# A change to a kernel

A Trainium2 kernel in Tile. Each change is traced through the code before it is run; then its result is given, and at the end why.

## The inputs

From the reference program:

~~~python
D_MODEL = 2048
BATCH = 1
SEQ = 256
DEPTH = 1
CTX_LEN = 256
GRID_W = 64
EPS = 1e-6
N_MOD = 6
D_MIX = D_MODEL
HY_W = D_MIX // 2
HY_GROUPS = 8
HY_ORDER = 2
HY_PROJ = (HY_ORDER + 1) * HY_W
HY_CONV = 3
HY_POS_EMB = 33
HY_FILT_H = 64
HY_TARGET = 1e-2
HY_FAST = 0.3
HY_SLOW = 1.5
SSD_W = D_MIX - HY_W
SSD_HEADDIM = 64
SSD_HEADS = SSD_W // SSD_HEADDIM
SSD_GROUPS = 2
SSD_HPG = SSD_HEADS // SSD_GROUPS
SSD_STATE = 128
SSD_CONV = 3
SSD_CHUNK = 128
SSD_XBC = SSD_W + 2 * SSD_GROUPS * SSD_STATE
SSD_DT = 2 * SSD_HEADS
PROJ_W = HY_PROJ + SSD_XBC + SSD_DT + SSD_W
D_FF = 4 * D_MODEL
kernel_name = 'hyena_ssd_parallel_prefix_dit'
_drawn_inputs = setup_inputs
def setup_inputs(seed: int = 0) -> dict:
    key = jax.random.key(seed)
    ks = jax.random.split(key, 32)
    def nrm(k, shape, scale):
        return scale * jax.random.normal(k, shape, jnp.float32)
    D = D_MODEL
    dt0 = jnp.exp(jax.random.uniform(ks[20], (DEPTH, 2, SSD_HEADS), jnp.float32, math.log(1e-3), math.log(1e-1)))
    return {
        'x': nrm(ks[0], (BATCH, SEQ, D), 1.0),
        'c': nrm(ks[1], (BATCH, D), 1.0),
        'ctx': nrm(ks[2], (BATCH, CTX_LEN, D), 1.0),
        'c_ctx': nrm(ks[3], (D,), 1.0),
        'w_ada': nrm(ks[4], (DEPTH, D, N_MOD * D), 0.5 * D ** -0.5),
        'b_ada': nrm(ks[5], (DEPTH, N_MOD * D), 0.02),
        'norm1_w': 1.0 + nrm(ks[6], (DEPTH, D), 0.05),
        'w_in': nrm(ks[7], (DEPTH, D, PROJ_W), D ** -0.5),
        'hy_conv_w': nrm(ks[8], (DEPTH, HY_CONV, HY_PROJ), HY_CONV ** -0.5),
        'hy_conv_b': nrm(ks[9], (DEPTH, HY_PROJ), 0.02),
        'filt_w1': nrm(ks[10], (DEPTH, HY_POS_EMB, HY_FILT_H), HY_POS_EMB ** -0.5),
        'filt_b1': nrm(ks[11], (DEPTH, HY_FILT_H), 0.1),
        'filt_freq': 1.0 + nrm(ks[12], (DEPTH, HY_FILT_H), 0.1),
        'filt_w2': nrm(ks[13], (DEPTH, HY_FILT_H, HY_FILT_H), HY_FILT_H ** -0.5),
        'filt_b2': nrm(ks[14], (DEPTH, HY_FILT_H), 0.1),
        'filt_w3': nrm(ks[15], (DEPTH, HY_FILT_H, HY_ORDER * 2 * HY_W), HY_FILT_H ** -0.5),
        'hy_bias': nrm(ks[16], (DEPTH, HY_ORDER, HY_W), 0.1),
        'hy_norm_w': 1.0 + nrm(ks[17], (DEPTH, HY_W), 0.05),
        'ssd_conv_w': nrm(ks[18], (DEPTH, SSD_CONV, SSD_XBC), SSD_CONV ** -0.5),
        'ssd_conv_b': nrm(ks[19], (DEPTH, SSD_XBC), 0.02),
        'dt_bias': dt0 + jnp.log(-jnp.expm1(-dt0)),
        'a_log': jnp.log(jax.random.uniform(ks[21], (DEPTH, 2, SSD_HEADS), jnp.float32, 1.0, 16.0)),
        'ssd_d': 1.0 + nrm(ks[22], (DEPTH, SSD_HEADS), 0.05),
        'ssd_norm_w': 1.0 + nrm(ks[23], (DEPTH, SSD_W), 0.05),
        'w_out': nrm(ks[24], (DEPTH, D_MIX, D), D_MIX ** -0.5),
        'norm2_w': 1.0 + nrm(ks[25], (DEPTH, D), 0.05),
        'w_mlp1': nrm(ks[26], (DEPTH, D, D_FF), D ** -0.5),
        'w_mlp2': nrm(ks[27], (DEPTH, D_FF, D), D_FF ** -0.5),
        'final_norm_w': 1.0 + nrm(ks[28], (D,), 0.05),
    }
def setup_inputs(seed=0):
    import zlib
    import numpy as np
    out = dict(_drawn_inputs(seed))
    spreads = {}
    factors = {'ctx': 6.777,
     'c_ctx': 7.991,
     'hy_conv_b': 3.814,
     'hy_norm_w': 5.451,
     'ssd_conv_b': 8.0,
     'ssd_d': 8.0,
     'ssd_norm_w': 5.447,
     'norm2_w': 4.285}
    for name, (base, spread) in spreads.items():
        noise = np.random.default_rng([zlib.crc32(name.encode()), seed]).standard_normal(out[name].shape)
        drawn = base * np.exp(spread * noise) if base else spread * noise
        out[name] = jnp.asarray(drawn.astype(out[name].dtype))
    for name, factor in factors.items():
        out[name] = (out[name] * factor).astype(out[name].dtype)
    return out
~~~

## The kernel

This version passes the check below.

~~~python
import math
import numpy as np
import concourse.bass as bass
import concourse.bacc as bacc
import concourse.tile as tile
from concourse import mybir
from concourse.bass_utils import run_bass_kernel_spmd
F32 = mybir.dt.float32
F32R = mybir.dt.float32r
AF = mybir.ActivationFunctionType
ALU = mybir.AluOpType
D = 2048
L = 256
KT = 16
EPS = 1e-6
MAGIC = 12582912.0
PC = {}
_off = 0
for _n, _w in (("bada", 96), ("n1w", 16), ("n2w", 16), ("fnw", 16), ("hcw", 72), ("hcb", 24), ("scw", 36),
               ("scb", 12), ("hyb", 16), ("hnw", 8), ("ssd", 8), ("snw", 8), ("c", 16), ("cc", 16)):
    PC[_n] = (_off, _w)
    _off += _w
NPC = _off
CS = {}
_off = 0
for _n, _w in (("ident", 128), ("ones", 128), ("tle", 128), ("tge", 128), ("ugt", 128), ("ult", 128),
               ("fc", 256), ("fs", 256), ("gc", 256), ("gs", 256), ("sel4", 4), ("sel2", 4), ("sel64", 32),
               ("strip", 63)):
    CS[_n] = (_off, _w)
    _off += _w
NCS = _off
def shape_constants():
    a = np.zeros((128, NCS), np.float64)
    def put(name, v):
        o, w = CS[name]
        a[:v.shape[0], o:o + w] = v
    i = np.arange(128)
    put("ident", np.eye(128))
    put("ones", np.ones((128, 128)))
    put("tle", i[:, None] <= i[None, :])
    put("tge", i[:, None] >= i[None, :])
    put("ugt", i[:, None] > i[None, :])
    put("ult", i[:, None] < i[None, :])
    w = 2 * np.pi * (i + 0.5) / 512
    n = 2 * i[None, :] + np.arange(2)[:, None]
    ang = n[:, :, None] * w[None, None, :]
    put("fc", np.concatenate([np.cos(ang[0]), np.cos(ang[1])], axis=1))
    put("fs", np.concatenate([np.sin(ang[0]), np.sin(ang[1])], axis=1))
    put("gc", np.concatenate([np.cos(ang[0]).T, np.cos(ang[1]).T], axis=1) / 256)
    put("gs", np.concatenate([np.sin(ang[0]).T, np.sin(ang[1]).T], axis=1) / 256)
    s4 = np.zeros((128, 4))
    for v, r in enumerate((0, 32, 1, 33)):
        s4[r, v] = 1
        s4[r + 64, v] = 1
    put("sel4", s4)
    s2 = np.zeros((128, 4))
    for j in range(4):
        s2[32 * j, j] = 1
    put("sel2", s2)
    s6 = np.zeros((128, 32))
    for r in range(64):
        s6[r, r % 32] = 1
    put("sel64", s6)
    st = np.zeros((128, 63))
    st[:, 31] = 1
    put("strip", st)
    cst = a.astype(np.float32)
    f32 = np.float32
    t = np.linspace(0.0, 1.0, L, dtype=f32)
    wv = (f32(2.0 * math.pi) * np.arange(L, dtype=f32) / f32(L)).astype(f32)
    f = np.linspace(1e-4, 15, 16, dtype=f32)
    fw = (f[None, :] * wv[:, None]).astype(f32).astype(np.float64)
    feats = np.concatenate([t[:, None], np.cos(fw), -np.sin(fw)], axis=1)
    order = np.concatenate([np.arange(0, L, 2), np.arange(1, L, 2)])
    featsT = np.ascontiguousarray(feats[order].T.astype(f32))
    dl = np.abs(np.linspace(math.log(1e-2) / 1.5, math.log(1e-2) / 0.3, 1024, dtype=f32)).astype(np.float64)
    env = np.exp(-t.astype(np.float64)[:, None] * dl[None, :])[order]
    env = np.ascontiguousarray(env.reshape(2, 128, 1024).astype(f32))
    return cst, featsT, env
NB4 = 21
BOOST = 400
ADA = (1, 0, 0, 0)
AR = (2, 2, 2, 2, 200)
def build(tc, A, out, mark=lambda s: None):
    nc = tc.nc
    V, S, G, T = nc.vector, nc.scalar, nc.gpsimd, nc.tensor
    pools = []
    def pool(**kw):
        p = tc.tile_pool(**kw)
        pools.append(p)
        return p.__enter__()
    cn = pool(name="cn", bufs=1)
    wp = pool(name="wp", bufs=1)
    bp = pool(name="bp", bufs=1)
    tp = pool(name="tp", bufs=1)
    pp = pool(name="pp", bufs=1, space=bass.MemoryType.PSUM)
    def mk(p, name, cols, bufs, dt=F32):
        def f(d=dt):
            return p.tile([128, cols], d, name=name, tag=name, bufs=bufs)
        return f
    raw = mk(wp, "raw", 2048, 3)
    hl = mk(wp, "hl", 1024, 6, F32R)
    ra = mk(wp, "ra", 1024, 2)
    b4 = mk(bp, "b4", 1024, NB4)
    t2 = mk(tp, "t2", 512, 8)
    t1 = mk(tp, "t1", 256, 4)
    g1 = mk(tp, "g1", 256, 3)
    psum = mk(pp, "ps", 512, 4)
    pgemm = mk(pp, "pg", 512, 3)
    pada = mk(pp, "pa", 512, 1)
    xc = [bp.tile([128, 1024], F32, name=f"xc{i}") for i in range(8)]
    def mm(o, l, r, start, stop):
        T.matmul(o, l, r, start=start, stop=stop)
    def split(src, cols=1024):
        h, l = hl(), hl()
        with tc.high_priority(BOOST):
            S.copy(h[:, :cols], src)
            V.tensor_sub(l[:, :cols], src, h[:, :cols])
        return h, l
    def b4split(src):
        hi, lo = b4(F32R), b4(F32R)
        S.copy(hi, src)
        V.tensor_sub(lo, src, hi)
        return hi, lo
    def sl4(tiles, i):
        return tiles[i // 4][:, 256 * (i % 4):256 * (i % 4) + 256]
    mark('parameters and constants')
    pc = cn.tile([128, NPC], F32, name="pc")
    nc.sync.dma_start(pc, A["pcols"])
    fpt = b4()
    fp = fpt[0:64, 0:131]
    ft = fpt[0:33, 256:512]
    nc.sync.dma_start(fp[0:33, 0:64], A["filt_w1"])
    nc.sync.dma_start(fp[:, 64:131], A["filtp"])
    nc.sync.dma_start(ft, A["featsT"])
    cst = cn.tile([128, NCS], F32, name="cst")
    nc.sync.dma_start(cst, A["cst"])
    rep = cn.tile([128, 64], F32, name="rep")
    nc.sync.dma_start(rep, A["rep"])
    fw3 = []
    for i in range(4):
        fw3.append(b4())
        nc.sync.dma_start(fw3[i][0:64], A["filt_w3"][:, 1024 * i:1024 * i + 1024])
    env = []
    for par in range(2):
        env.append(b4())
        nc.sync.dma_start(env[par], A["env"][par])
    xq, cq = xc[0:4], xc[4:8]
    for src, tiles in (("xT", xq), ("cT", cq)):
        for q in range(4):
            nc.sync.dma_start(tiles[q], A[src][:, 1024 * q:1024 * q + 1024])
    def P(name, i, n=1):
        o = PC[name][0] + i
        return pc[:, o:o + n]
    def C(name, lo=0, hi=None):
        o, w = CS[name]
        return cst[:, o + lo:o + (w if hi is None else hi)]
    mark('silu(c), silu(c_ctx) as stat')
    csT = cn.tile([128, KT, 32], F32, name="csT")
    G.memset(csT, 0.0)
    th = cn.tile([128, 32], F32, name="th")
    hc = cn.tile([128, 32], F32, name="hc")
    V.tensor_scalar(hc, P("c", 0, 32), 0.5, None, op0=ALU.mult)
    S.activation(th, P("c", 0, 32), AF.Tanh, scale=0.5)
    for j in range(2):
        V.scalar_tensor_tensor(csT[:, :, j], th[:, 16 * j:16 * j + 16], 1.0, hc[:, 16 * j:16 * j + 16],
                               op0=ALU.add, op1=ALU.mult)
    sw = cn.tile([128, 48], F32, name="sw")
    V.tensor_scalar(sw, pc[:, PC["scw"][0]:PC["scw"][0] + 48], 0.5, None, op0=ALU.mult)
    def rstd_of(ss, rows, n):
        v, s, r = t1()[:rows], t1()[:rows], t1()[:rows]
        V.tensor_scalar(v, ss, 1.0 / n, EPS, op0=ALU.mult, op1=ALU.add)
        S.activation(s, v, AF.Sqrt)
        V.reciprocal(r, s)
        V.tensor_mul(s, v, r)
        V.tensor_mul(s, s, r)
        V.tensor_scalar(s, s, -0.5, 1.5, op0=ALU.mult, op1=ALU.add)
        V.tensor_mul(r, r, s)
        return r
    def colsum(chunks, pt):
        ps = pt()
        V.memset(ps, 0.0) if len(chunks) < 4 else None
        n = len(chunks[0])
        for i in range(n):
            for j, ch in enumerate(chunks):
                mm(ps[32 * j:32 * j + 32, :], C("ones", 0, 32), ch[i], i == 0, i == n - 1)
        return columns(ps, pt)
    def columns(ps, pt, sel="sel2"):
        ev = tp.tile([128, 512], F32, name="ev", tag="ev", bufs=1) if pt is pada else t2()
        S.copy(ev, ps)
        po = pt()[:, :16]
        for m in range(4):
            mm(po[:, 4 * m:4 * m + 4], ev[:, 128 * m:128 * m + 128], C(sel), True, True)
        return po
    mark('hyena filters and their spec')
    def sine_layer(ps, bcol, o):
        u, k, r = t1()[0:64], t1()[0:64], t1()[0:64]
        V.tensor_scalar(u, ps, bcol, fp[:, 129:130], op0=ALU.add, op1=ALU.mult)
        V.tensor_scalar(k, u, 1.0 / (2 * math.pi), MAGIC, op0=ALU.mult, op1=ALU.add)
        V.tensor_scalar(k, k, MAGIC, None, op0=ALU.subtract)
        V.scalar_tensor_tensor(r, k, -6.28125, u, op0=ALU.mult, op1=ALU.add)
        V.scalar_tensor_tensor(r, k, -(2 * math.pi - 6.28125), r, op0=ALU.mult, op1=ALU.add)
        V.tensor_scalar(r, r, 3.1415925, -3.1415925, op0=ALU.min, op1=ALU.max)
        S.activation(o, r, AF.Sin)
    hdt = b4()
    hd1, hd2, hdb = [hdt[0:64, 256 * i:256 * i + 256] for i in range(3)]
    ps = psum()[0:64, 0:256]
    mm(ps, fp[0:33, 0:64], ft, True, True)
    sine_layer(ps, fp[:, 128:129], hd1)
    ps = psum()[0:64, 0:256]
    mm(ps, fp[:, 64:128], hd1, True, True)
    sine_layer(ps, fp[:, 130:131], hd2)
    V.tensor_copy(hdb, hd2)
    V.memset(hdb[:, 0:1], 0.0)
    def norm_in(tiles):
        acc = None
        for q in range(4):
            sq = b4()
            S.activation(sq, tiles[q], AF.Square)
            if acc is None:
                acc = sq
            else:
                G.tensor_add(acc, acc, sq)
        ps = pgemm()[:, :256]
        for k in range(4):
            mm(ps, C("ones"), acc[:, 256 * k:256 * k + 256], k == 0, k == 3)
        r = rstd_of(ps, 128, D)
        for q in range(4):
            v = tiles[q].rearrange("p (k t) -> p k t", k=4)
            V.tensor_mul(v, v, r.unsqueeze(1).broadcast_to([128, 4, 256]))
    KP, KM = {}, {}
    abst = [b4(), b4()]
    for o in range(2):
        norm_in((xq, cq)[o])
        for hf in range(2):
            fsl = slice(512 * hf, 512 * hf + 512)
            hs, hd = b4(), b4()
            am = abst[o][:, fsl]
            for par in range(2):
                psl = slice(512 * par, 512 * par + 512)
                tl = slice(128 * par, 128 * par + 128)
                pf, pb = psum(), psum()
                mm(pf, hd2[:, tl], fw3[2 * o][0:64, fsl], True, True)
                mm(pb, hdb[:, tl], fw3[2 * o + 1][0:64, fsl], True, True)
                a, b = t2(), t2()
                V.tensor_mul(a, pf, env[par][:, fsl])
                V.tensor_mul(b, pb, env[par][:, fsl])
                V.tensor_add(hs[:, psl], a, b)
                V.tensor_sub(hd[:, psl], a, b)
                for y in (a, b):
                    if par == 0 and y is a:
                        S.activation(am, y, AF.Abs)
                    else:
                        S.activation(y, y, AF.Abs)
                        G.tensor_add(am, am, y)
            kp, km = b4(), b4()
            KP[o, hf], KM[o, hf] = kp, km
            for half, (src, F) in enumerate(((hs, "fc"), (hd, "fs"))):
                pe, po = psum(), psum()
                mm(pe, C(F, 0, 128), src[:, 0:512], True, True)
                mm(po, C(F, 128, 256), src[:, 512:1024], True, True)
                e = t2()
                S.copy(e, po)
                V.tensor_add(kp[:, 512 * half:512 * half + 512], pe, e)
                V.tensor_sub(km[:, 512 * half:512 * half + 512], pe, e)
    rn = cn.tile([128, 16], F32, name="rn")
    ps = colsum([[abst[j // 2][:, 512 * (j % 2):512 * (j % 2) + 512]] for j in range(4)], psum)
    V.tensor_scalar(rn, ps.rearrange("p (m j) -> p j m", j=4), EPS, None, op0=ALU.add)
    V.reciprocal(rn, rn)
    mark('modulation, h, and the proje')
    modL = cn.tile([128, 2, KT], F32, name="modL")
    modC = cn.tile([128, 2, KT], F32, name="modC")
    hL_ = []
    NS = 10
    dacc = cn.tile([64, 512], F32, name="dacc")
    ut = {}
    def unit_acc(u):
        s = (u + 2) % 10
        if s // 2 not in ut:
            ut[s // 2] = (xc[0], xc[4])[s // 2] if s < 4 else b4()
        return ut[s // 2][:, 512 * (s % 2):512 * (s % 2) + 512]
    def ada_first(q):
        pa = pada()
        for k2 in range(8):
            w = raw()
            nc.sync.dma_start(w, A["ada1"][q, k2])
            for k in range(2):
                kt = 2 * k2 + k
                for ch in range(2):
                    j = 2 * k + ch
                    mm(pa[32 * j:32 * j + 32, :], csT[:, kt, :],
                       w[:, 1024 * k + 512 * ch:1024 * k + 512 * ch + 512], k2 == 0, k2 == 7)
            yield pa
    nxt = ada_first(0)
    for q in range(4):
        for pa in nxt:
            pass
        nxt = ada_first(q + 1) if q < 3 else iter(())
        po = columns(pa, pada, "sel4")
        sl = slice(4 * q, 4 * q + 4)
        pv = po.rearrange("p (m v) -> p v m", v=4)
        for v, mod in ((2, modC), (0, modL)):
            V.tensor_add(mod[:, 0, sl], pv[:, v], P("bada", 4 * q, 4))
            V.tensor_add(mod[:, 1, sl], pv[:, v + 1], P("bada", 16 + 4 * q, 4))
            V.scalar_tensor_tensor(mod[:, 1, sl], mod[:, 1, sl], 1.0, P("n1w", 4 * q, 4), op0=ALU.add, op1=ALU.mult)
        hq = {}
        for nm, tiles, mod in (("C", cq, modC), ("L", xq, modL)):
            x = tiles[q]
            for k in range(4):
                kt = 4 * q + k
                xs = x[:, 256 * k:256 * k + 256]
                V.tensor_scalar(xs, xs, mod[:, 1, kt:kt + 1], mod[:, 0, kt:kt + 1], op0=ALU.mult, op1=ALU.add)
            hq[nm] = b4split(x)
        hL_.append(hq["L"])
        for g in range(3):
            cols = 2048 if g < 2 else 1152
            w = raw()
            nc.sync.dma_start(w[:, :cols], A["wS"][q][:, 2048 * g:2048 * g + cols])
            for hf in range(2 if g < 2 else 1):
                wh, wl = split(w[:, 1024 * hf:1024 * hf + 1024])
                for uu in range(2):
                    u = 4 * g + 2 * hf + uu
                    ps = pgemm()
                    for ci, nm in enumerate("CL"):
                        hi, lo = hq[nm]
                        o = ps[:, 256 * ci:256 * ci + 256]
                        for k in range(4):
                            ws = slice(512 * uu + 128 * k, 512 * uu + 128 * k + 128)
                            rs = slice(256 * k, 256 * k + 256)
                            mm(o, wh[:, ws], hi[:, rs], k == 0, False)
                            mm(o, wh[:, ws], lo[:, rs], False, False)
                            mm(o, wl[:, ws], hi[:, rs], False, k == 3)
                    if q == 0:
                        S.copy(unit_acc(u), ps)
                    else:
                        V.tensor_add(unit_acc(u), ps, unit_acc(u))
            for _ in range(4):
                pa = next(nxt, None) or pa
            if g == 2:
                dh = tp.tile([128, 4, 128], F32R, name="dh", tag="dh", bufs=1)
                G.memset(dh.bitcast(F32), 0.0)
                dv = w[:, 1024:1152].rearrange("p (k c) -> p k c", k=4)
                S.copy(dh[:, :, 0:32], dv)
                V.tensor_sub(dh[:, :, 32:64], dv, dh[:, :, 0:32])
                ps = pgemm()
                for ci, nm in enumerate("CL"):
                    hi, lo = hq[nm]
                    o = ps[:, 256 * ci:256 * ci + 256]
                    for k in range(4):
                        rs = slice(256 * k, 256 * k + 256)
                        mm(o, dh[:, k], hi[:, rs], k == 0, False)
                        mm(o, dh[:, k], lo[:, rs], False, k == 3)
                if q == 0:
                    S.copy(dacc, ps[0:64])
                else:
                    V.tensor_add(dacc, ps[0:64], dacc)
    mark('a raw tile of 16 blocks of w')
    def gemm16(dram, blocks):
        w = raw()
        with tc.high_priority(BOOST):
            nc.sync.dma_start(w, dram)
        for hf in range(2):
            wh, wl = split(w[:, 1024 * hf:1024 * hf + 1024])
            for i in range(8):
                o, (hi, lo), st, sp = blocks[8 * hf + i]
                ws = slice(128 * i, 128 * i + 128)
                mm(o, wh[:, ws], hi, st, False)
                mm(o, wh[:, ws], lo, False, False)
                mm(o, wl[:, ws], hi, False, sp)
    def part(parts, k):
        hi, lo = parts[k // 4]
        s = slice(256 * (k % 4), 256 * (k % 4) + 256)
        return hi[:, s], lo[:, s]
    def unit(dram, parts):
        ps = pgemm()[:, :256]
        gemm16(dram, [(ps, part(parts, k), k == 0, k == 15) for k in range(16)])
        return ps
    mark('the other modulation vectors')
    modR = cn.tile([128, 4, KT], F32, name="modR")
    def finish(v, po, j0, nj):
        d = modR[:, v].rearrange("p (j m) -> p j m", j=4)[:, j0:j0 + nj]
        V.tensor_add(d, po.rearrange("p (m j) -> p j m", j=4)[:, 0:nj],
                     P("bada", 32 + 16 * v, 16).rearrange("p (j m) -> p j m", j=4)[:, j0:j0 + nj])
        if v == 2:
            V.scalar_tensor_tensor(d, d, 1.0, P("n2w", 0, 16).rearrange("p (j m) -> p j m", j=4)[:, j0:j0 + nj],
                                   op0=ALU.add, op1=ALU.mult)
    def ada_vector(v):
        for h in range(2):
            acc = b4()
            for kt in range(KT):
                w = ra()
                nc.sync.dma_start(w, A["ada2"][v, kt][:, 1024 * h:1024 * h + 1024])
                c = csT[:, kt, 0:1]
                if kt == 0:
                    V.tensor_scalar(acc, w, c, None, op0=ALU.mult)
                else:
                    V.scalar_tensor_tensor(acc, w, c, acc, op0=ALU.mult, op1=ALU.add)
                yield
            finish(v, colsum([[acc[:, 0:512]], [acc[:, 512:1024]]], pada), 2 * h, 2)
    def ada_tensor(v):
        ps = pada()
        for kt in range(KT):
            for h in range(2):
                w = ra()
                nc.sync.dma_start(w, A["ada2"][v, kt][:, 1024 * h:1024 * h + 1024])
                for j in range(2):
                    jj = 2 * h + j
                    mm(ps[32 * jj:32 * jj + 32, :], csT[:, kt, :], w[:, 512 * j:512 * j + 512], kt == 0, kt == 15)
                yield
        finish(v, columns(ps, pada), 0, 4)
    def ada_all():
        for v, e in enumerate(ADA):
            yield from (ada_tensor if e else ada_vector)(v)
    ada_it = ada_all()
    def ada(n):
        for _ in range(n):
            next(ada_it, None)
    mark('centred convolution of three')
    def taps(y, src, w0, w2, rw):
        a = y.rearrange("p (r t) -> p r t", t=rw)
        b = src.rearrange("p (r t) -> p r t", t=rw)
        V.scalar_tensor_tensor(a[:, :, 1:], b[:, :, :rw - 1], w0, a[:, :, 1:], op0=ALU.mult, op1=ALU.add)
        V.scalar_tensor_tensor(a[:, :, :rw - 1], b[:, :, 1:], w2, a[:, :, :rw - 1], op0=ALU.mult, op1=ALU.add)
    def conv_silu(u, acc, o=None):
        y, tt = t2(), t2()
        S.activation(y, acc, AF.Identity, bias=sw[:, 36 + u:37 + u], scale=sw[:, 12 + u:13 + u])
        w0, w2 = sw[:, u:u + 1], sw[:, 24 + u:25 + u]
        taps(y[:, :256], acc[:, :256], w0, w2, 256)
        taps(y[:, 256:], acc[:, 256:], w0, w2, 64)
        S.activation(tt, y, AF.Tanh)
        o = y if o is None else o
        V.scalar_tensor_tensor(o, tt, 1.0, y, op0=ALU.add, op1=ALU.mult)
        return o
    mark('dt of all four chunks, token')
    dtt = cn.tile([128, 4, 32], F32, name="dtt")
    da = cn.tile([128, 4, 32], F32, name="da")
    neg = cn.tile([128, 32], F32, name="neg")
    S.activation(neg, rep[:, 32:64], AF.Exp)
    ps = psum()[:, :128]
    for c in range(4):
        mm(ps[:, 32 * c:32 * c + 32], dacc[:, 128 * c:128 * c + 128], C("sel64")[0:64], True, True)
    spt = [t2(), t2()]
    v, e, s, u2 = [spt[0][:, 128 * i:128 * i + 128] for i in range(4)]
    pl = spt[1][:, 0:128]
    V.tensor_add(v.rearrange("p (c h) -> p c h", c=4), ps.rearrange("p (c h) -> p c h", c=4),
                 rep[:, 0:32].unsqueeze(1).broadcast_to([128, 4, 32]))
    S.activation(e, v, AF.Abs)
    S.activation(e, e, AF.Exp, scale=-1.0)
    V.tensor_scalar(s, e, 2.0, None, op0=ALU.add)
    V.reciprocal(s, s)
    V.tensor_mul(s, s, e)
    V.tensor_mul(u2, s, s)
    V.tensor_scalar(pl, u2, 2.0 / 17, 2.0 / 15, op0=ALU.mult, op1=ALU.add)
    for n in (13, 11, 9, 7, 5, 3, 1):
        V.tensor_mul(pl, pl, u2)
        V.tensor_scalar(pl, pl, 2.0 / n, None, op0=ALU.add)
    V.tensor_mul(pl, pl, s)
    dtf = dtt.rearrange("p c h -> p (c h)")
    V.scalar_tensor_tensor(dtf, v, 0.0, pl, op0=ALU.max, op1=ALU.add)
    V.scalar_tensor_tensor(da, dtt, -1.0, neg.unsqueeze(1).broadcast_to([128, 4, 32]), op0=ALU.mult, op1=ALU.mult)
    mark('decays: exp of sums of da, e')
    ps = psum()[:, :192]
    f, b = slice(0, 16), slice(16, 32)
    def dsum(col, n, terms):
        for i, (m, r) in enumerate(terms):
            mm(ps[:, col:col + n], C(m), r, i == 0, i == len(terms) - 1)
    dsum(0, 32, [("tle", da[:, 2:4, f])])
    dsum(32, 32, [("tge", da[:, 2:4, b])])
    dsum(64, 16, [("ugt", da[:, 2, f])])
    dsum(80, 16, [("ugt", da[:, 0, f]), ("ones", da[:, 1, f])])
    dsum(96, 16, [("ugt", da[:, 1, f])])
    dsum(112, 16, [("ult", da[:, 0, b])])
    dsum(128, 16, [("ult", da[:, 1, b]), ("ones", da[:, 0, b])])
    dsum(144, 16, [("ult", da[:, 3, b])])
    dsum(160, 16, [("ones", da[:, 2, f])])
    dsum(176, 16, [("ones", da[:, 3, b])])
    ex = cn.tile([128, 192], F32, name="ex")
    S.activation(ex, ps, AF.Exp)
    wst = cn.tile([128, 6, 16], F32, name="wst")
    V.tensor_mul(wst[:, 0], ex[:, 64:80], dtt[:, 2, f])
    V.tensor_mul(wst[:, 1:3], ex[:, 80:112].rearrange("p (c h) -> p c h", c=2), dtt[:, 0:2, f])
    V.tensor_mul(wst[:, 3:5], ex[:, 112:144].rearrange("p (c h) -> p c h", c=2), dtt[:, 0:2, b])
    V.tensor_mul(wst[:, 5], ex[:, 144:160], dtt[:, 3, b])
    mark('B of both streams, C of the ')
    BT = [b4(), b4()]
    for g in range(2):
        bt = conv_silu(8 + g, unit_acc(8 + g), BT[g][:, 0:512])
        ps = psum()
        for c in range(4):
            T.transpose(ps[:, 128 * c:128 * c + 128], bt[:, 128 * c:128 * c + 128], C("ident"))
        S.copy(BT[g][:, 512:1024], ps)
    CT = cn.tile([128, 512], F32, name="CT").rearrange("p (g t) -> p g t", g=2)
    for g in range(2):
        ps = unit(A["wL"][g], hL_)
        u = 10 + g
        y, tt = g1(), g1()
        S.activation(y, ps, AF.Identity, bias=sw[:, 36 + u:37 + u], scale=sw[:, 12 + u:13 + u])
        taps(y, ps, sw[:, u:u + 1], sw[:, 24 + u:25 + u], 64)
        S.activation(tt, y, AF.Tanh)
        V.scalar_tensor_tensor(CT[:, g], tt, 1.0, y, op0=ALU.add, op1=ALU.mult)
        ada(AR[0])
    CBf, CBb = [cn.tile([128, 512], F32, name=f"CB{i}") for i in range(2)]
    ps = psum()
    for c in range(2):
        for g in range(2):
            mm(ps[:, 256 * c + 128 * g:256 * c + 128 * g + 128],
               BT[g][:, 256 + 128 * c:384 + 128 * c], CT[:, g, 128 * c:128 * c + 128], True, True)
    pv = ps.rearrange("p (x l) -> p x l", x=4)
    for dst, m in ((CBf, "tle"), (CBb, "tge")):
        V.tensor_mul(dst.rearrange("p (x l) -> p x l", x=4), pv, C(m).unsqueeze(1).broadcast_to([128, 4, 128]))
    CBv = [x.rearrange("p (c g l) -> p c g l", c=2, g=2) for x in (CBf, CBb)]
    mark('the scan, two heads at a tim')
    yS = [xc[0], xc[4]]
    def scan_unit(i):
        g = i // 4
        h2 = slice(2 * i, 2 * i + 2)
        xs = conv_silu(i, unit_acc(i))
        E = []
        for d in range(2):
            R = t2()
            G.tensor_tensor(R.rearrange("p (c h l) -> p c h l", c=2, h=2),
                            C("tle" if d == 0 else "tge").unsqueeze(1).unsqueeze(1).broadcast_to([128, 2, 2, 128]),
                            da[:, 2:4, 16 * d + 2 * i:16 * d + 2 * i + 2].unsqueeze(3).broadcast_to([128, 2, 2, 128]),
                            op=ALU.mult)
            ps = psum()
            mm(ps, C("ugt" if d == 0 else "ult"), R, True, True)
            S.activation(R, ps, AF.Exp)
            for c in range(2):
                for h in range(2):
                    hs = slice(256 * c + 128 * h, 256 * c + 128 * h + 128)
                    dc = 16 * d + 2 * i + h
                    V.scalar_tensor_tensor(R[:, hs], R[:, hs], dtt[:, 2 + c, dc:dc + 1], CBv[d][:, c, g],
                                           op0=ALU.mult, op1=ALU.mult)
            E.append(R)
        V.tensor_add(E[0], E[0], E[1])
        Gt = E[0]
        pt = psum()
        for n, c in enumerate((2, 0, 1, 3)):
            T.transpose(pt[:, 128 * n:128 * n + 128], xs[:, 128 * c:128 * c + 128], C("ident"))
        xt = t1()
        S.copy(xt.rearrange("p (c f) -> p c f", c=2),
               pt.rearrange("p (c f) -> p c f", c=4)[:, 0::3])
        xw = [t2(), t2()]
        for d in range(2):
            V.tensor_mul(xw[d][:, 0:384].rearrange("p (c h f) -> p c h f", c=3, h=2),
                         pt[:, 128 * d:128 * d + 384].rearrange("p (c h f) -> p c h f", c=3, h=2),
                         wst[:, 3 * d:3 * d + 3, h2].unsqueeze(3).broadcast_to([128, 3, 2, 64]))
        pS = psum()
        Bt = BT[g][:, 512:1024]
        def st(col, terms):
            for n, (c, w) in enumerate(terms):
                mm(pS[:, col:col + 128], Bt[:, 128 * c:128 * c + 128], w, n == 0, n == len(terms) - 1)
        st(0, [(0, xw[0][:, 128:256]), (1, xw[0][:, 256:384])])
        st(384, [(0, xw[1][:, 0:128]), (1, xw[1][:, 128:256])])
        st(256, [(2, xw[0][:, 0:128])])
        st(128, [(3, xw[1][:, 256:384])])
        Sx = t2()
        pS2 = pS.rearrange("p (c f) -> p c f", c=4)
        S.copy(Sx.rearrange("p (c f) -> p c f", c=4)[:, 0::3], pS2[:, 0::3])
        for d, (src, add) in enumerate(((0, 256), (384, 128))):
            for h in range(2):
                o = slice(add + 64 * h, add + 64 * h + 64)
                V.scalar_tensor_tensor(Sx[:, o], Sx[:, src + 64 * h:src + 64 * h + 64],
                                       ex[:, 160 + 16 * d + 2 * i + h:161 + 16 * d + 2 * i + h], pS[:, o],
                                       op0=ALU.mult, op1=ALU.add)
        po = psum()
        yo = t2()
        for c in range(2):
            mm(po[:, 256 * c:256 * c + 256], CT[:, g, 128 * c:128 * c + 128], Sx[:, 256 * c:256 * c + 256], True, True)
            V.tensor_mul(yo[:, 256 * c:256 * c + 256].rearrange("p (d h f) -> p d h f", d=2, h=2),
                         po[:, 256 * c:256 * c + 256].rearrange("p (d h f) -> p d h f", d=2, h=2),
                         ex[:, 0:64].rearrange("p (d c h) -> p d c h", d=2, c=2)[:, :, c, h2]
                         .unsqueeze(3).broadcast_to([128, 2, 2, 64]))
        yp = psum()
        for c in range(2):
            o = yp[:, 128 * c:128 * c + 128]
            for d in range(2):
                mm(o, yo[:, 256 * c + 128 * d:256 * c + 128 * d + 128], C("ident"), d == 0, False)
            for h in range(2):
                mm(o[64 * h:64 * h + 64], xt[:, 128 * c + 64 * h:128 * c + 64 * h + 64],
                   Gt[:, 256 * c + 128 * h:256 * c + 128 * h + 128], False, True)
        V.scalar_tensor_tensor(sl4(yS, i), xs[:, 256:512], P("ssd", i), yp[:, 0:256], op0=ALU.mult, op1=ALU.add)
    def hy_unit(j, dst):
        ps = unit(A["wL"][2 + j], hL_)
        S.activation(dst, ps, AF.Identity, bias=P("hcb", j), scale=P("hcw", 24 + j))
        taps(dst, ps, P("hcw", j), P("hcw", 48 + j), 64)
    vT, x1, x2 = [xc[1], xc[5]], [xc[2], xc[6]], [xc[3], xc[7]]
    for i in range(8):
        scan_unit(i)
        for n in (2 * i, 2 * i + 1):
            hy_unit(n, sl4(vT if n < 8 else x1, n % 8))
            ada(AR[1])
    mark('long convolution of one orde')
    def long_conv(o, z, gate, filler):
        for hf in range(2):
            zt = b4()
            for par in range(2):
                ps = psum()
                for i in range(4):
                    T.transpose(ps[:, 128 * i:128 * i + 128],
                                z[hf].rearrange("p (k t r) -> p k t r", k=4, r=2)[:, i, :, par], C("ident"))
                S.copy(zt[:, 512 * par:512 * par + 512], ps)
            ZP, ZM = b4(), b4()
            for h, F in enumerate(("fc", "fs")):
                pe, po = psum(), psum()
                mm(pe, C(F, 0, 128), zt[:, 0:512], True, True)
                mm(po, C(F, 128, 256), zt[:, 512:1024], True, True)
                e = t2()
                S.copy(e, po)
                sl = slice(512 * h, 512 * h + 512)
                V.tensor_add(ZP[:, sl], pe, e)
                V.tensor_sub(ZM[:, sl], pe, e)
            filler()
            res = []
            for Z, K in ((ZP, KP[o, hf]), (ZM, KM[o, hf])):
                a, m = b4(), t2()
                V.tensor_mul(a[:, 0:512], Z[:, 0:512], K[:, 0:512])
                V.tensor_mul(m, Z[:, 512:1024], K[:, 512:1024])
                V.tensor_sub(a[:, 0:512], a[:, 0:512], m)
                m = t2()
                V.tensor_mul(a[:, 512:1024], Z[:, 0:512], K[:, 512:1024])
                V.tensor_mul(m, Z[:, 512:1024], K[:, 0:512])
                V.tensor_add(a[:, 512:1024], a[:, 512:1024], m)
                res.append(a)
            pev, pod = ZP, ZM
            V.tensor_add(pev, res[0], res[1])
            V.tensor_sub(pod, res[0], res[1])
            for i2 in range(2):
                ps = psum()
                for ii in range(2):
                    i = 2 * i2 + ii
                    for par, src in enumerate((pev, pod)):
                        oo = ps[:, 256 * ii + 128 * par:256 * ii + 128 * par + 128]
                        mm(oo, src[:, 128 * i:128 * i + 128], C("gc", 128 * par, 128 * par + 128), True, False)
                        mm(oo, src[:, 512 + 128 * i:512 + 128 * i + 128], C("gs", 128 * par, 128 * par + 128), False, True)
                for ii in range(2):
                    i = 4 * hf + 2 * i2 + ii
                    t = t1()
                    S.activation(t, ps[:, 256 * ii:256 * ii + 256], AF.Copy, scale=rn[:, 8 * o + i:8 * o + i + 1])
                    t = t.rearrange("p (r t) -> p r t", r=2)
                    zv = sl4(z, i).rearrange("p (t r) -> p r t", r=2)
                    gv = sl4(gate, i).rearrange("p (t r) -> p r t", r=2)
                    V.scalar_tensor_tensor(t, zv, P("hyb", 8 * o + i), t, op0=ALU.mult, op1=ALU.add)
                    V.tensor_mul(gv, gv, t)
            filler()
    def fill_x2():
        for _ in range(2):
            n = next(x2_it)
            hy_unit(16 + n, sl4(x2, n))
            ada(AR[2])
    x2_it = iter(range(8))
    long_conv(0, vT, x1, fill_x2)
    mark('gate, norm and split of the ')
    ySp = []
    z_it = iter(range(8))
    pz = []
    def z_unit():
        i = next(z_it)
        ps = unit(A["wL"][26 + i], hL_)
        tt, sq = g1(), g1()
        S.activation(tt, ps, AF.Tanh, scale=0.5)
        V.scalar_tensor_tensor(tt, tt, 1.0, ps, op0=ALU.add, op1=ALU.mult)
        yl = sl4(yS, i)
        V.scalar_tensor_tensor(yl, tt, 0.5, yl, op0=ALU.mult, op1=ALU.mult)
        S.activation(sq, yl, AF.Square)
        if i % 4 == 0:
            pz.append(pada()[:, :256])
        mm(pz[-1], C("ones"), sq, i % 4 == 0, i % 4 == 3)
        if i % 4 == 3:
            r = rstd_of(pz[-1], 128, 512)
            for k in range(i - 3, i + 1):
                V.scalar_tensor_tensor(sl4(yS, k), sl4(yS, k), P("snw", k), r, op0=ALU.mult, op1=ALU.mult)
            ySp.append(b4split(yS[i // 4]))
    def fill_z():
        z_unit()
        z_unit()
    long_conv(1, x1, x2, fill_z)
    mark('output projection and gated ')
    xr = []
    def wo_tile(phase, j, parts):
        pss = pgemm()
        if phase == 0 and j % 2 == 0:
            xr.append(b4())
            nc.sync.dma_start(xr[-1], A["xT"][:, 512 * j:512 * j + 1024])
        gemm16(A["wO"][phase, j], [(pss[:, 256 * (n // 8):256 * (n // 8) + 256], part(parts, n % 8), n % 8 == 0,
                                    n % 8 == 7) for n in range(16)])
        for n in range(2):
            i = 2 * j + n
            xl = sl4(xr, i)
            V.scalar_tensor_tensor(xl, pss[:, 256 * n:256 * n + 256], modR[:, 0, i:i + 1], xl, op0=ALU.mult, op1=ALU.add)
            if phase == 1:
                sumsq(i)
    ss = cn.tile([128, 256], F32, name="ss")
    def sumsq(i):
        if i == 0:
            S.activation(ss, sl4(xr, i), AF.Square)
        else:
            sq = g1()
            S.activation(sq, sl4(xr, i), AF.Square)
            V.tensor_add(ss, ss, sq)
    for j in range(2):
        ada(AR[3])
    ada(64 if not ADA[0] else 0)
    mark('norm and split of the long c')
    pn = pada()[0:32, 0:256]
    for i in range(8):
        sq = t1()
        S.activation(sq, sl4(x2, i), AF.Square)
        mm(pn, C("strip", 31 - i, 63 - i), sq, i == 0, i == 7)
    rh = rstd_of(pn, 32, 128)
    yHp = []
    for hf in range(2):
        for i4 in range(4):
            i = 4 * hf + i4
            ps = psum()[:, :256]
            mm(ps, C("ident", i, i + 1)[0:32].broadcast_to([32, 128]), rh, True, True)
            V.scalar_tensor_tensor(sl4(x2, i), sl4(x2, i), P("hnw", i), ps, op0=ALU.mult, op1=ALU.mult)
        yHp.append(b4split(x2[hf]))
    for phase in range(2):
        for j in range(8):
            wo_tile(phase, j, (ySp, yHp)[phase])
            ada(AR[3])
    ada(AR[4])
    def rstd_all():
        ps = psum()[:, :256]
        mm(ps, C("ones"), ss, True, True)
        return rstd_of(ps, 128, D)
    r = rstd_all()
    h2 = []
    for q in range(4):
        h = b4()
        for k in range(4):
            i = 4 * q + k
            hv = h[:, 256 * k:256 * k + 256]
            V.scalar_tensor_tensor(hv, sl4(xr, i), modR[:, 2, i:i + 1], r, op0=ALU.mult, op1=ALU.mult)
            S.activation(hv, hv, AF.Identity, bias=modR[:, 1, i:i + 1])
        h2.append(b4split(h))
    mark('MLP, 2048 hidden channels at')
    hid = {}
    def up(blk):
        for q in range(4):
            h = b4()
            for k in range(4):
                u = 4 * q + k
                ps = unit(A["w1"][16 * blk + u], h2)
                hv = h[:, 256 * k:256 * k + 256]
                S.activation(hv, ps, AF.Relu)
                V.tensor_mul(hv, hv, hv)
                ada(2)
            hid[blk, q] = b4split(h)
    def down(blk):
        parts = [hid[blk, q] for q in range(4)]
        for i in range(16):
            ps = unit(A["w2"][16 * blk + i], parts)
            xl = sl4(xr, i)
            V.scalar_tensor_tensor(xl, ps, modR[:, 3, i:i + 1], xl, op0=ALU.mult, op1=ALU.add)
            if blk == 3:
                sumsq(i)
    for blk in range(4):
        up(blk)
        if blk == 0:
            ada(200)
        down(blk)
    r = rstd_all()
    ov = out.rearrange("(k p) t -> p k t", p=128)
    for q in range(4):
        for k in range(4):
            i = 4 * q + k
            xl = sl4(xr, i)
            V.scalar_tensor_tensor(xl, xl, P("fnw", i), r, op0=ALU.mult, op1=ALU.mult)
        nc.sync.dma_start(ov[:, 4 * q:4 * q + 4, :], xr[q].rearrange("p (k t) -> p k t", k=4))
    for p in reversed(pools):
        p.__exit__(None, None, None)
def pack(inp):
    a = {k: np.asarray(v) for k, v in inp.items()}
    def col(v):
        return v.reshape(-1, 128).T
    def tok(x):
        return np.ascontiguousarray(x.T.reshape(16, 128, 256).transpose(1, 0, 2).reshape(128, 4096))
    def rep64(v):
        return np.broadcast_to(v[:, None], (v.shape[0], 64)).reshape(-1)
    r = {}
    r["xT"] = tok(a["x"][0])
    r["cT"] = tok(a["ctx"][0])
    cols = [col(a["b_ada"][0]), col(a["norm1_w"][0]), col(a["norm2_w"][0]), col(a["final_norm_w"]),
            col(a["hy_conv_w"][0].reshape(-1)), col(a["hy_conv_b"][0]), col(a["ssd_conv_w"][0].reshape(-1)),
            col(a["ssd_conv_b"][0]), col(a["hy_bias"][0].reshape(-1)), col(a["hy_norm_w"][0]),
            col(rep64(a["ssd_d"][0])), col(a["ssd_norm_w"][0]), col(a["c"][0]), col(a["c_ctx"])]
    r["pcols"] = np.ascontiguousarray(np.concatenate(cols, axis=1))
    rp = np.concatenate([a["dt_bias"][0].reshape(-1), a["a_log"][0].reshape(-1)])
    r["rep"] = np.ascontiguousarray(np.broadcast_to(rp[None, :], (128, 64)))
    r["cst"], r["featsT"], r["env"] = shape_constants()
    r["filt_w1"] = np.ascontiguousarray(a["filt_w1"][0])
    r["filtp"] = np.ascontiguousarray(np.concatenate(
        [a["filt_w2"][0], a["filt_b1"][0][:, None], a["filt_freq"][0][:, None], a["filt_b2"][0][:, None]], axis=1))
    r["filt_w3"] = np.ascontiguousarray(a["filt_w3"][0])
    wa = a["w_ada"][0]
    r["ada1"] = np.ascontiguousarray(
        wa[:, :4096].reshape(8, 2, 128, 2, 4, 512).transpose(4, 0, 2, 1, 3, 5).reshape(4, 8, 128, 2048))
    r["ada2"] = np.ascontiguousarray(wa[:, 4096:].reshape(16, 128, 4, 2048).transpose(2, 0, 1, 3))
    wi = a["w_in"][0]
    w4 = wi[:, 3072:4352].reshape(4, 4, 128, 10, 128).transpose(0, 2, 3, 1, 4).reshape(4, 128, 5120)
    wd = wi[:, 4608:4640].reshape(4, 4, 128, 32).transpose(0, 2, 1, 3).reshape(4, 128, 128)
    r["wS"] = np.ascontiguousarray(np.concatenate([w4, wd], axis=2))
    def units(w):
        k, n = w.shape
        return w.reshape(k // 128, 128, n // 128, 128).transpose(2, 1, 0, 3).reshape(n // 128, 128, k)
    r["wL"] = np.ascontiguousarray(np.concatenate(
        [units(wi[:, 4352:4608]), units(wi[:, 0:3072]), units(wi[:, 4640:5664])], axis=0))
    wo = a["w_out"][0]
    r["wO"] = np.ascontiguousarray(np.stack(
        [units(wo[lo:lo + 1024]).reshape(8, 2, 128, 1024).transpose(0, 2, 1, 3).reshape(8, 128, 2048)
         for lo in (1024, 0)]))
    r["w1"] = np.ascontiguousarray(units(a["w_mlp1"][0]))
    w2 = a["w_mlp2"][0]
    r["w2"] = np.ascontiguousarray(np.concatenate([units(w2[2048 * b:2048 * b + 2048]) for b in range(4)], axis=0))
    return r
def program(arrays, mark=None):
    nc = bacc.Bacc("TRN2", target_bir_lowering=False, num_devices=1,
                   dynamic_dma_scratch_size=1024)
    aps = {}
    for name, v in arrays.items():
        aps[name] = nc.dram_tensor(f"in_{name}_dram", v.shape, mybir.dt.from_np(v.dtype), kind="ExternalInput").ap()
    out = nc.dram_tensor("out_0_dram", (D, L), F32, kind="ExternalOutput").ap()
    with tile.TileContext(nc) as tc:
        build(tc, aps, out, *([] if mark is None else [lambda s: mark(nc, s)]))
    return nc
def kernel(**inputs):
    arrays = pack(inputs)
    nc = program(arrays)
    r = run_bass_kernel_spmd(nc, [{f"in_{k}_dram": v for k, v in arrays.items()}], core_ids=[0])
    y = r.results[0]["out_0_dram"]
    return np.ascontiguousarray(y.T).reshape(1, L, D)
~~~

## The check

Each version is built for the chip and then run in the instruction-level simulator with its race detector on. The run must end, and the outputs must be finite and agree with the reference within bounds. A version can fail by a data race, a semaphore race, a deadlock, NaN or inf, wrong values, a read of memory that it has not written, or a refusal by the build. The simulator fills memory that was never written with NaN and refuses most reads of bytes that still belong to an earlier tile. Tile gives a tile its slot at its first write; tiles of one tag take their slots in the order in which the code first writes them, while other ready work may be reordered; a deadlock over slots is found when the kernel is built.

## Change 1, to the kernel above

~~~diff
--- before.py
+++ after.py
@@ -79,8 +79,8 @@
     return cst, featsT, env
 NB4 = 21
 BOOST = 400
-ADA = (1, 0, 0, 0)
-AR = (2, 2, 2, 2, 200)
+ADA = (1, 1, 0, 0)
+AR = (3, 3, 3, 1, 2)
 def build(tc, A, out, mark=lambda s: None):
     nc = tc.nc
     V, S, G, T = nc.vector, nc.scalar, nc.gpsimd, nc.tensor
~~~

### Trace

1. The diff has two hunks' worth of constants.
 - `ADA` goes from (1,0,0,0) to (1,1,0,0). Modulation vector 1 moves from `ada_vector` (a `b4` accumulator) to `ada_tensor` (an open `pada` tile, PSUM tag "pa", bufs=1).
 - `AR` goes from (2,2,2,2,200) to (3,3,3,1,2). This changes how many generator steps run at each site, hence where `ra`, `b4`, `pa`, `ev` and `modR` are touched.

2. Steps per vector. `ada_tensor` yields inside `for h`, so 16*2 = 32. `ada_vector` also yields 2*16 = 32. There are 128 yields in all. The last `finish` of a vector runs on the next call, so v0 completes on call 33, v1 on 65, v2 on 97 and v3 on 129.

3. Calls under the new `AR`.
 - C units: 2*3 gives 6.
 - Scan: 16*3 brings the count to 54.
 - `fill_x2`: `long_conv` calls `filler()` twice per `hf`, so 4 fillers of 2 units make 8*3, reaching 78.
 - `for j in range(2): ada(AR[3])` reaches 80, and `ada(64 if not ADA[0] else 0)` adds 0.
 - Output projection: 16*1 reaches 96.
 - `ada(AR[4])` covers 97 and 98.
 - `up(0)`: 16*2 covers 99 to 130.

4. Is any `modR` column read before it is written? `modR[:, 0]` is read in `wo_tile`, and call 33 falls in the scan. `modR[:, 1]` and `modR[:, 2]` are read in the `h2` loop. Vector 1 is done at call 65 inside `long_conv(0)`. Vector 2 has exactly 96 as its last yield, so its second half is unwritten after the projection. Call 97, the first of `ada(AR[4])`, resumes past that yield and runs `finish(v, ..., 2*h, 2)` with h=1 before `r = rstd_all()`. Two calls are enough, by a margin of one. `modR[:, 3]` is read in `down(0)`. Call 129 is the first call of unit 15 in `up(0)`, and `ada(200)` follows anyway. All four are written before their reads.

5. Does the open "pa" tile of v1 block another "pa" user? It opens on call 33, which is the last call of the ninth scan `ada(3)`, after v0's `po` has been read. It closes on call 65, in the fourth `ada(3)` of `long_conv(0)` (calls 64 to 66). Between those, the scan uses `psum`, `hy_unit` uses `pgemm`, and `long_conv` uses `psum`. The next users are `pz.append(pada()...)` in `long_conv(1)` and `pn`, both after call 65. No `ada` call occurs in `fill_z`. While `pn` is open, no call runs, and calls 79 and 80 before it belong to v2's h=0 accumulation, which holds no PSUM. v2's first `colsum` is at call 81, after `pn` is consumed. No slot cycle arises.

6. Are v1's accumulation bits sound over the long interval? Each jj writes its own 32 partitions, with `kt == 0` as start. The Trainium skill's PSUM page says a first matmul clears the bank's bits only on the quadrants it writes, so the four groups are independent. `csT` columns 2 to 31 are zeroed by `G.memset(csT, 0.0)`, so all 128 rows are written before `S.copy(ev, ps)`. `sel2` selects row 32*j, the c row, which is the value wanted for v=1.

7. Do the `b4` slots (21) hold? Scan: hL 8, KP/KM 8, BT 2 and `ut` 3 make 21, and v1 no longer adds an accumulator there. v2's first accumulator appears at call 65, at the end of hf=0 in `long_conv(0)`, when one KP/KM pair is finished. For hf=1: 8+6+1 plus ZP, ZM and two products is 19. Order 1, hf=0: 8+4+1+4 = 17, and the first `ySp` pair comes with its closing filler. Hf=1 is no larger.

8. MLP is the new place, because v3 now overlaps `up(0)`. At q=3: xr 4, h2 8, hid 6, h 1 and accumulator 1 make 20. `b4split` then wants hi and lo, 22 if the accumulator remained. v3's second accumulator is last read by `colsum` on call 129, after unit 15 but before `hid[blk, q] = b4split(h)` in code order. That `colsum` needs only "pa" and `ev`, so lo takes the freed slot. At call 113 (unit 7) the two accumulators overlap with 4+8+2+1, which is 17. `down(0)` and later blocks carry no accumulator.

9. `ra` (2 slots) and `ev` (1) are used in code order; each reuse waits on earlier readers only, and those do not depend on later tiles.

10. No fault was found. The riskiest access is `modR[:, 2]` in the `h2` loop, closed by call 97 in `ada(AR[4])`; next is the `b4` peak at q=3, closed by call 129 preceding `b4split`. The forecast is a pass.

Verdict before the run: it passes the check (chance of passing: 93 in 100).

### Result

The version passed the check.

## Why change 1 passed

A near version read memory that it had not written, or went out of bounds:

~~~text
RuntimeError: Attempt to read data for sbuf tensor modR_1960 (id: 207) accessed memory that's uninitialized
~~~

From that version to this one:

~~~diff
--- before.py
+++ after.py
@@ -81,5 +81,5 @@
 BOOST = 400
 ADA = (1, 1, 0, 0)
-AR = (3, 3, 3, 1, 0)
+AR = (3, 3, 3, 1, 2)
 def build(tc, A, out, mark=lambda s: None):
     nc = tc.nc
~~~

The narrowest place is `modR[:, 2, i:i + 1]` in the `h2` loop. Vector 2 is built by `ada_vector`, a generator that writes `modR` only when it is resumed after the sixteenth yield of each half, in `finish(v, ..., 2 * h, 2)`.

With `AR = (3, 3, 3, 1, 2)` the calls number 6 + 48 + 24 + 2 + 16 = 96 before `ada(AR[4])`. Vector 2 owns yields 65 to 96, so call 96 stops at its last yield, with `finish` for `h = 1` still pending. That `finish` writes columns 8 to 15. `ada(AR[4])` makes calls 97 and 98; call 97 runs the pending `finish` before `r = rstd_all()` and the loop.

The near version differs only in `AR[4] = 0`. Call 97 then falls in `up(0)`, after the loop, and the message reports an uninitialized read of `modR_1960`. The message names the tensor only; by the code the read is likely the vector 2 column at `i = 8`. In the first kernel `ada(AR[4])` made 200 calls, enough to finish everything.

The deciding rule comes from the code and the message: a generator's write after its last yield needs one further resumption before the read.

The trace in hindsight. The forecast was right. Step 4 decided it: it placed the second `finish` of vector 2 on call 97 and found `ada(AR[4])` "enough by a margin of one" in substance, and the near version's message confirms that a count of 96 falls short.

The call counts, the window of the open "pa" tile (calls 33 to 65) and the `b4` totals in steps 7 and 8 recount correctly.

The pass settles, for the build and the simulator, the open doubts over the single "pa" slot and the `b4` demand at q=3, where the second accumulator of vector 3 is released at call 129. Behaviour on the chip was not run.

To carry over. When a change alters how many times a generator is advanced between fixed points, count the resumption that runs the code after the last yield: 96 yields here needed a 97th call before `modR` could be read.
